# A change to a kernel

A Trainium2 kernel in Tile. Each change is traced through the code before it is run; then its result is given, and at the end why.

## The inputs

From the reference program:

~~~python
D_MODEL = 1024
BATCH = 1
SEQ = 512
DEPTH = 1
CHUNK = 64
EPS = 1e-6
POOL_WINDOWS = (2, 4, 8, 16)
POOL_WIDTH = D_MODEL
POOL_GROUP = POOL_WIDTH // len(POOL_WINDOWS)
LRU_WIDTH = D_MODEL
LRU_BLOCKS = 16
LRU_BLOCK = LRU_WIDTH // LRU_BLOCKS
CONV_WIDTH = 4
LRU_C = 8.0
SB_HEADS = 8
SB_HEAD_DIM = 128
SB_WIDTH = SB_HEADS * SB_HEAD_DIM
Q_BLOCK = 128
N_BRANCH = 3
IN_COLS = POOL_WIDTH + LRU_WIDTH + 3 * SB_WIDTH + N_BRANCH * D_MODEL
D_FF = ((8 * D_MODEL + 3 * 256 - 1) // (3 * 256)) * 256
kernel_name = "hybrid_pool_rglru_stickbreak_block"
_drawn_inputs = setup_inputs
def setup_inputs(seed: int = 0) -> dict:
    key = jax.random.key(seed)
    ks = jax.random.split(key, 24)
    f32 = jnp.float32
    nrm = lambda k, shape, s: jax.random.normal(k, shape, f32) * s
    u = jax.random.uniform(ks[13], (DEPTH, LRU_WIDTH), f32, minval=0.9, maxval=0.999)
    p = u ** (1.0 / LRU_C)
    lru_lambda = jnp.log(p) - jnp.log1p(-p)
    return {
        "x": nrm(ks[0], (BATCH, SEQ, D_MODEL), 1.0),
        "norm_mix": 1.0 + nrm(ks[1], (DEPTH, D_MODEL), 0.02),
        "w_in": nrm(ks[2], (DEPTH, D_MODEL, IN_COLS), D_MODEL ** -0.5),
        "b_gate": nrm(ks[3], (DEPTH, N_BRANCH * D_MODEL), 0.01),
        "w_pool": nrm(ks[4], (DEPTH, len(POOL_WINDOWS), POOL_GROUP, POOL_GROUP), POOL_GROUP ** -0.5),
        "pool_scale": 1.0 + nrm(ks[5], (DEPTH, POOL_WIDTH), 0.1),
        "conv_w": nrm(ks[6], (DEPTH, CONV_WIDTH, LRU_WIDTH), CONV_WIDTH ** -0.5),
        "conv_b": nrm(ks[7], (DEPTH, LRU_WIDTH), 0.01),
        "w_rg": nrm(ks[8], (DEPTH, LRU_BLOCKS, LRU_BLOCK, LRU_BLOCK), LRU_BLOCK ** -0.5),
        "b_rg": nrm(ks[9], (DEPTH, LRU_WIDTH), 0.01),
        "w_ig": nrm(ks[10], (DEPTH, LRU_BLOCKS, LRU_BLOCK, LRU_BLOCK), LRU_BLOCK ** -0.5),
        "b_ig": nrm(ks[11], (DEPTH, LRU_WIDTH), 0.01),
        "lru_lambda": lru_lambda,
        "q_norm": 1.0 + nrm(ks[14], (DEPTH, SB_HEAD_DIM), 0.02),
        "k_norm": 1.0 + nrm(ks[15], (DEPTH, SB_HEAD_DIM), 0.02),
        "w_branch": nrm(ks[16], (DEPTH, N_BRANCH, D_MODEL, D_MODEL), D_MODEL ** -0.5),
        "w_out": nrm(ks[17], (DEPTH, D_MODEL, D_MODEL), D_MODEL ** -0.5),
        "norm_ffn": 1.0 + nrm(ks[18], (DEPTH, D_MODEL), 0.02),
        "w_ffn_gate": nrm(ks[19], (DEPTH, D_MODEL, D_FF), D_MODEL ** -0.5),
        "w_ffn_up": nrm(ks[20], (DEPTH, D_MODEL, D_FF), D_MODEL ** -0.5),
        "w_ffn_down": nrm(ks[21], (DEPTH, D_FF, D_MODEL), D_FF ** -0.5),
    }
def setup_inputs(seed=0):
    import zlib
    import numpy as np
    out = dict(_drawn_inputs(seed))
    spreads = {}
    factors = {'norm_mix': 3.849,
     'b_gate': 8.0,
     'b_rg': 56.405,
     'b_ig': 48.043,
     'q_norm': 8.0,
     'k_norm': 8.0,
     'norm_ffn': 4.571,
     'conv_b': 6.204}
    for name, (base, spread) in spreads.items():
        noise = np.random.default_rng([zlib.crc32(name.encode()), seed]).standard_normal(out[name].shape)
        drawn = base * np.exp(spread * noise) if base else spread * noise
        out[name] = __import__('jax').numpy.asarray(drawn.astype(out[name].dtype))
    for name, factor in factors.items():
        out[name] = (out[name] * factor).astype(out[name].dtype)
    return out
~~~

## The kernel

This version passes the check below. Parts that the changes do not touch are left out, as marked.

~~~python
from contextlib import ExitStack
import concourse.bass as bass
import concourse.tile as tile
from concourse import mybir
from concourse.masks import make_identity
from concourse._compat import with_exitstack
F32 = mybir.dt.float32
F32R = mybir.dt.float32r
BF16 = mybir.dt.bfloat16
AF = mybir.ActivationFunctionType
ALU = mybir.AluOpType
AX = mybir.AxisListType
PSUM = bass.MemoryType.PSUM
P = 128
S = 512
D = 1024
KT = D // P
NS = S // P
DFF = 2816
NF = DFF // P
EPS = 1e-6
# ... lines 22 to 26 left out
    ("b_rg", 8), ("b_ig", 8), ("lru_lambda", 8), ("q_norm", 1), ("k_norm", 1), ("norm_ffn", 8),
]
VOFF = {}
_o = 0
for _n, _s in VEC_SIZES:
    VOFF[_n] = _o
    _o += _s
NV = _o
ZSEG = {3: (0, 512), 0: (512, 128), 2: (640, 384), 1: (1024, 256)}
ZW = 1280
WTSEG = {0: (0, 0, 4), 1: (512, 1, 3), 3: (896, 2, 2), 2: (1152, 2, 2)}
WTW = 1408
@with_exitstack
def layer_kernel(ctx: ExitStack, tc: tile.TileContext, x, xt, vecs, w_in, w_pool, w_rg, w_ig,
                 w_branch, w_out, w_fg, w_fu, w_fd, out):
    nc = tc.nc
    act = nc.scalar.activation
    dve = nc.vector
    cst = ctx.enter_context(tc.tile_pool(name="cst", bufs=1))
    wp = ctx.enter_context(tc.tile_pool(name="wp", bufs=3))
    mp = ctx.enter_context(tc.tile_pool(name="mp", bufs=8))
    specs = []
    def cols(ap, k0, nk, c0, nc_):
        return ap[k0 * P:(k0 + nk) * P, c0:c0 + nc_].rearrange("(k p) c -> p k c", p=P)
    def add_chunk256(key, ap, c0):
        specs.append((key + (0,), cols(ap, 0, 4, c0, 256), 4, 256))
        specs.append((key + (1,), cols(ap, 4, 4, c0, 256), 4, 256))
    def add_qkv(g):
        for t in range(3):
            add_chunk256(("qkv", g, t), w_in, 2048 + t * 1024 + g * 256)
    def add_gate(br, c):
# ... lines 58 to 68 stand in the diff
        add_gate(1, c)
        add_branch(1, c)
    add_qkv(1)
    for c in range(2, 4):
        add_gate(1, c)
# ... lines 74 to 83 stand in the diff
        add_chunk256(("fg", c), w_fg, c * 256)
        add_chunk256(("fu", c), w_fu, c * 256)
    for e in range(2):
        for k in range(NF // 2):
            specs.append((("fd", e, k), cols(w_fd, 2 * k, 2, e * 512, 512), 2, 512))
    ready = {}
    state = {"i": 0}
    def load_split(src, shape, name, hl_alloc, dma_only=False):
        raw = wp.tile(shape, F32, tag="raw", name="raw" + name)
        nc.sync.dma_start(raw, src)
        hi, lo = hl_alloc(name)
        def split():
            act(hi, raw, AF.Copy)
            dve.tensor_tensor(lo, raw, hi.bitcast(F32), ALU.subtract)
        if dma_only:
            return hi, lo, split
        split()
        return hi, lo
    def emit_next():
        i = state["i"]
        if i >= len(specs):
            return
        key, src, a, b = specs[i]
        state["i"] = i + 1
        ready[key] = load_split(src, [P, a, b], str(i), lambda n: (
            wp.tile([P, a, b], F32R, tag="whi", name="whi" + n),
            wp.tile([P, a, b], F32R, tag="wlo", name="wlo" + n)))
    def weights(*key):
        while key not in ready:
            emit_next()
        while len(ready) < 3 and state["i"] < len(specs):
            emit_next()
        return ready.pop(key)
    def mm3(ps, lh, ll, rh, rl, start, stop):
        nc.tensor.matmul(ps, lh, rh, start=start, stop=False)
        nc.tensor.matmul(ps, lh, rl, start=False, stop=False)
        nc.tensor.matmul(ps, ll, rh, start=False, stop=stop)
    vt = cst.tile([P, NV], F32, tag="vt", name="vt")
    nc.sync.dma_start(vt, vecs)
    def vcol(name, i=0):
        o = VOFF[name] + i
        return vt[:, o:o + 1]
    idn = cst.tile([P, P], F32, tag="idn", name="idn")
    make_identity(nc, idn)
    ones = cst.tile([P, P], F32, tag="ones", name="ones")
    nc.gpsimd.memset(ones, 1.0)
    def rsqrt(y, ms, n, sfx):
        t = cst.tile([P, n], F32, tag="rsq" + sfx, name="rsq" + sfx)
        act(t, ms, AF.Ln)
        act(t, t, AF.Exp, scale=-0.5)
        dve.tensor_tensor(y, t, t, ALU.mult)
        dve.tensor_tensor(y, y, ms, ALU.mult)
# ... lines 136 to 157 stand in the diff
            hl = slot_r(f"hl{k}")
            gcol = vcol("norm_mix", k)
# ... lines 160 to 170 stand in the diff
        make_identity(nc, idb)
        mask = cst.tile([P, P], BF16, tag="mask", name="mask")
        nc.gpsimd.memset(mask, 0.0)
        nc.gpsimd.affine_select(out=mask, in_=mask, compare_op=ALU.is_gt, fill=NEG, base=0,
                                pattern=[[-1, P]], channel_multiplier=1)
        invpos = cst.tile([P, 16], F32, tag="invpos", name="invpos")
        for i in range(16):
            nc.gpsimd.memset(invpos[:, i:i + 1], 1.0 / (i + 1))
        wth = ap1.tile([P, WTW], F32R, tag="wth", name="wth")
        wtl = ap1.tile([P, WTW], F32R, tag="wtl", name="wtl")
        zpad = slice(WTSEG[3][0], WTSEG[3][0] + P)
        nc.gpsimd.memset(wth[:, zpad].bitcast(F32), 0.0)
        nc.gpsimd.memset(wtl[:, zpad].bitcast(F32), 0.0)
        rx16 = cst.tile([P, 16], F32, tag="rx16", name="rx16")
        rx2 = cst.tile([P, 16], F32, tag="rx2", name="rx2")
# ... lines 186 to 200 stand in the diff
                dg = slot(f"dg{s}")
                dve.tensor_scalar(dg[:, 0:P], idn, rx[:, s:s + 1], None, ALU.mult)
                nc.tensor.matmul(ps[:, s * P:(s + 1) * P], ones, dg[:, 0:P], start=True, stop=True)
            dve.tensor_copy(rb, ps)
            for t in range(2):
                for j in range(2):
                    dve.tensor_copy(rx16.rearrange("p (t s j) -> p t s j", t=2, j=2)[:, t, :, j], rx)
            dve.tensor_tensor(rx2, rx16, rx16, ALU.mult)
            dve.tensor_scalar(rx2, rx2, 1.0 / HD, None, ALU.mult)
        qg = cst.tile([P, 1], F32, tag="qg", name="qg")
        dve.tensor_scalar(qg, vcol("q_norm"), QSCALE, None, ALU.mult)
        lam = vt[:, VOFF["lru_lambda"]:VOFF["lru_lambda"] + 8]
        lt = [cst.tile([P, 8], F32, tag=f"lt{i}", name=f"lt{i}") for i in range(5)]
        nlam, eb, ex, s2, acc = lt
        dve.tensor_scalar(nlam, lam, -1.0, None, ALU.mult)
        dve.tensor_tensor(ex, nlam, lam, ALU.min)
        nc.gpsimd.memset(eb, 2.718281828459045)
        nc.gpsimd.tensor_tensor(ex, eb, ex, ALU.pow)
        dve.tensor_scalar(s2, ex, 2.0, None, ALU.add)
        dve.reciprocal(s2, s2)
        dve.tensor_tensor(ex, ex, s2, ALU.mult)
        dve.tensor_tensor(s2, ex, ex, ALU.mult)
        dve.tensor_scalar(acc, s2, 1.0 / 17, 1.0 / 15, ALU.mult, ALU.add)
        for n in (13, 11, 9, 7, 5, 3, 1):
            dve.tensor_tensor(acc, acc, s2, ALU.mult)
            dve.tensor_scalar(acc, acc, 1.0 / n, None, ALU.add)
        dve.tensor_tensor(acc, acc, ex, ALU.mult)
        dve.tensor_scalar(nlam, nlam, 0.0, 0.5, ALU.max, ALU.mult)
        dve.tensor_tensor(acc, acc, nlam, ALU.add)
        cpos = cst.tile([P, 8], F32, tag="cpos", name="cpos")
# ... lines 231 to 254 stand in the diff
            for half in range(2):
                wh, wl = weights(*key, half)
                for h in range(2):
                    for s in (2 * h, 2 * h + 1):
                        ts_ = slice(s * P, (s + 1) * P)
                        for kk in range(4):
                            k = 4 * half + kk
                            mm3(pss[h][:, s % 2, :], ht[k][0][:, ts_], ht[k][1][:, ts_],
                                wh[:, kk, :], wl[:, kk, :], k == 0 and s % 2 == 0,
                                k == KT - 1 and s % 2 == 1)
                    tick(nticks)
            return pss
        ypool = []
        pool_p = {}
        pool_w = {}
        def load_pool_weights(h):
            raw = wp.tile([P, 4, 256], F32, tag="raw", name=f"rawp{h}")
            nc.sync.dma_start(raw, w_pool[2 * h:2 * h + 2].rearrange("g (k p) c -> p (g k) c", p=P))
            hi = ap1.tile([P, 4, 256], F32R, tag="lhr", name=f"wph{h}", bufs=1)
            lo = ap1.tile([P, 4, 256], F32R, tag="llr", name=f"wpl{h}", bufs=1)
# ... lines 275 to 291 stand in the diff
                dve.tensor_copy(nxt[:, 0:sh], prev[:, 0:sh])
                dve.tensor_tensor(nxt[:, sh:], prev[:, sh:], prev[:, 0:S - sh], ALU.add)
                prev = nxt
                sh *= 2
            dve.scalar_tensor_tensor(prev[:, 0:w - 1], prev[:, 0:w - 1], float(w),
                                     invpos[:, 0:w - 1], ALU.mult, ALU.mult)
            dve.scalar_tensor_tensor(u, prev, 1.0 / w, u, ALU.mult, ALU.subtract)
            ph = slot_r(f"ph{g}{j}")
            pl = slot_r(f"pl{g}{j}")
            act(ph, u, AF.Copy)
            dve.tensor_tensor(pl, u, ph.bitcast(F32), ALU.subtract)
            pool_p.setdefault(g, []).append((ph, pl))
        def pool_back(g, j):
            wh, wl = pool_w[g // 2]
            hl = pool_p[g]
            ps = paux.tile([P, S], F32, tag="aux", name=f"pps{g}{j}")
            for kk in range(2):
                k = 2 * (g % 2) + kk
                cs = slice(j * P, (j + 1) * P)
                mm3(ps, wh[:, k, cs], wl[:, k, cs], hl[kk][0], hl[kk][1], kk == 0, kk == 1)
            yh = slot_r(f"yph{g}{j}")
            yl = slot_r(f"ypl{g}{j}")
            sc = vcol("pool_scale", 2 * g + j)
# ... lines 315 to 333 stand in the diff
                gt = slot(f"gt{br}{c}{j}")
                dve.tensor_tensor(gt, pss[j], rb, ALU.mult)
# ... lines 336 to 351 stand in the diff
            nc.gpsimd.memset(raw, 0.0)
            bd = src.rearrange("(t two) i j -> two i t j", two=2)
            for two in range(2):
                q = slice(64 * two, 64 * two + 64)
                nc.sync.dma_start(raw[q, :, q], bd[two])
            hi = ap1.tile([P, 8, P], F32R, tag="lh" + nm, name="lh" + nm)
            lo = ap1.tile([P, 8, P], F32R, tag="ll" + nm, name="ll" + nm)
            act(hi, raw, AF.Copy)
            dve.tensor_tensor(lo, raw, hi.bitcast(F32), ALU.subtract)
# ... lines 361 to 366 stand in the diff
                dve.scalar_tensor_tensor(xc[:, d:], u[:, 0:S - d], vcol("conv_w", 8 * (3 - d) + ct),
                                         xc[:, d:], ALU.mult, ALU.add)
            xh = slot_r(f"xch{ct}")
            xl = slot_r(f"xcl{ct}")
            act(xh, xc, AF.Copy)
            dve.tensor_tensor(xl, xc, xh.bitcast(F32), ALU.subtract)
            lru[ct] = [xc, xh, xl]
        def lru_gates(ct):
            xc, xh, xl = lru[ct]
            res = []
            for (hi, lo), bn, nm in ((lw[0], "b_rg", "r"), (lw[1], "b_ig", "i")):
                ps = paux.tile([P, S], F32, tag="aux", name=f"lg{nm}{ct}")
                mm3(ps, hi[:, ct, :], lo[:, ct, :], xh, xl, True, True)
                t = slot(f"lt{nm}{ct}")
                act(t, ps, AF.Sigmoid, bias=vcol(bn, ct))
                res.append(t)
            r, ig = res
            dve.tensor_tensor(ig, ig, xc, ALU.mult)
            lru[ct] = [r, ig]
        def lru_tanh(cts):
            for ct in cts:
                t = slot(f"th{ct}")
                act(t, lru[ct][0], AF.Tanh, scale=cpos[:, ct:ct + 1])
                lru[ct].append(t)
        def lru_exp(cts):
            for ct in cts:
                r = lru[ct][0]
                act(r, r, AF.Exp, scale=cneg[:, ct:ct + 1])
        def lru_sqrt(cts):
            for ct in cts:
                s_ = slot(f"sq{ct}")
                act(s_, lru[ct][2], AF.Sqrt)
                lru[ct].append(s_)
        ylru = {}
        def lru_scan(ct):
            e, ix, t, s_ = lru.pop(ct)
            dve.scalar_tensor_tensor(t, e, 1.0, t, ALU.add, ALU.mult)
            dve.tensor_scalar(t, t, -1.0, 1.0, ALU.mult, ALU.add)
            dve.scalar_tensor_tensor(s_, t, 1.0, s_, ALU.add, ALU.mult)
            dve.tensor_tensor(s_, s_, ix, ALU.mult)
# ... lines 407 to 419 stand in the diff
                bg.append(lambda ct=2 * c + j, u=u: lru_conv(ct, u))
            for j in range(2):
                bg.append(lambda ct=2 * c + j: lru_gates(ct))
            if c % 2 == 1:
                cts = list(range(2 * c - 2, 2 * c + 2))
                for f in (lru_tanh, lru_exp, lru_sqrt):
# ... lines 426 to 434 stand in the diff
            rs = ap1.tile([P, 16], F32, tag="ars", name=f"ars{g}", bufs=2)
            for t in range(2):
                pss = tok_chunk(("qkv", g, t), nticks)
                for h in range(2):
                    act(qk[:, t, 2 * h:2 * h + 2, :], pss[h], AF.Copy)
                    sq = slot(f"sq{g}{t}{h}")
                    act(sq, pss[h].rearrange("p a b -> p (a b)"), AF.Square)
                    dve.tensor_reduce(ssq[:, 8 * t + 4 * h:8 * t + 4 * h + 4],
                                      sq.rearrange("p (a b) -> p a b", b=HD), AX.X, ALU.add)
            dve.tensor_tensor(ssq, ssq, rx2, ALU.mult)
            dve.tensor_scalar(ssq, ssq, EPS, None, ALU.add)
            rsqrt(rs, ssq, 16, f"q{g}")
            dve.tensor_tensor(rs, rs, rx16, ALU.mult)
            pss = tok_chunk(("qkv", g, 2), nticks)
            v = []
            for h in range(2):
                vh = slot_r(f"v{g}{h}h")
                vl = slot_r(f"v{g}{h}l")
                for i in range(2):
                    rc = rx[:, 2 * h + i:2 * h + i + 1]
                    c = slice(256 * i, 256 * i + 256)
                    act(vh[:, c], pss[h][:, i, :], AF.Copy, scale=rc)
                    dve.scalar_tensor_tensor(vl[:, c], pss[h][:, i, :], rc, vh[:, c].bitcast(F32),
                                             ALU.mult, ALU.subtract)
                v.append((vh, vl))
            return qk, v, rs
        def head_tasks(g, j, qk, v, rs):
            h = 2 * g + j
            st = {}
            def scale():
                for t in range(2):
                    blk = qk[:, t, :, j * HD:(j + 1) * HD]
                    r = rs.rearrange("p (t s j) -> p t s j", t=2, j=2)[:, t, :, j:j + 1]
                    dve.tensor_tensor(blk, blk, r.to_broadcast([P, NS, HD]), ALU.mult)
            def trans():
                for t, gcol in ((0, qg), (1, vcol("k_norm"))):
                    pt = paux.tile([P, S], F32, tag="aux", name=f"pq{h}{t}")
                    for s in range(NS):
                        nc.tensor.transpose(pt[:, s * P:(s + 1) * P],
                                            qk[:, t, s, j * HD:(j + 1) * HD], idn)
                    a = slot_r(f"qkh{h}{t}")
                    b = slot_r(f"qkl{h}{t}")
                    act(a, pt, AF.Copy, scale=gcol)
                    dve.scalar_tensor_tensor(b, pt, gcol, a.bitcast(F32), ALU.mult, ALU.subtract)
                    st[t] = (a, b)
            def scores():
# ... lines 481 to 483 left out
                for i in (3, 0, 2, 1):
                    c0, n = ZSEG[i]
                    ii = slice(i * P, (i + 1) * P)
                    w = max(n, 256)
                    mm3(z[:, c0:c0 + w], qh[:, ii], ql[:, ii], kh[:, 0:w], kl[:, 0:w], True, False)
                    nc.tensor.matmul(z[:, c0 + n - P:c0 + n], idb, mask, start=False, stop=True)
                A = ap1.tile([P, ZW], F32, tag="A", name=f"A{h}", bufs=2)
                zz = z[:, 0:ZW]
                act(A, zz, AF.Abs)
                act(A, A, AF.Exp, scale=-1.0)
                act(A, A, AF.Ln, bias=1.0)
                dve.scalar_tensor_tensor(A, zz, 0.0, A, ALU.max, ALU.add)
                for c0, n in ZSEG.values():
                    seg = A[:, c0:c0 + n][:, ::-1]
                    dve.tensor_tensor_scan(seg, ones[:, 0:1].to_broadcast([P, n]), seg, 0.0,
                                           ALU.mult, ALU.add)
                dve.tensor_tensor(A, zz, A, ALU.subtract)
                st["A"] = A
            def expw():
                A = st["A"]
                act(A, A, AF.Exp)
            def wtrans():
                A = st["A"]
                for c0, blocks in ((0, [(i, 0) for i in range(4)]),
                                   (512, [(i, 1) for i in range(1, 4)]),
                                   (1024, [(3, 3), (2, 2), (3, 2)])):
                    pt = paux.tile([P, S], F32, tag="aux", name=f"pw{h}_{c0}")
                    for n, (i, k) in enumerate(blocks):
                        zc = ZSEG[i][0] + k * P
                        nc.tensor.transpose(pt[:, n * P:(n + 1) * P], A[:, zc:zc + P], idn)
                    n = len(blocks) * P
                    act(wth[:, c0:c0 + n], pt[:, 0:n], AF.Copy)
                    dve.tensor_tensor(wtl[:, c0:c0 + n], pt[:, 0:n], wth[:, c0:c0 + n].bitcast(F32),
                                      ALU.subtract)
            def yout():
                ps = paux.tile([P, S], F32, tag="aux", name=f"py{h}")
                for n, k in enumerate((0, 1, 2, 3)):
                    c0, q0, nq = WTSEG[k]
                    vh, vl = v[k // 2]
# ... lines 523 to 531 stand in the diff
            nop = lambda: None
            bg.extend([a[0], a[1], b[0], a[2], b[1], nop, nop, a[3], nop, a[4], b[2], a[5],
                       nop, nop, b[3], nop, b[4], nop, b[5]])
        def gate_branch(br, cs):
            for c in cs:
                gts = gate_evac(br, c, chan_chunk(("gate", br, c), ht, 1))
                merge(br, c, chan_chunk(("br", br, c), ylru_hl, 1), gts)
        queue_attention(0, *qkv_group(0, 1))
        ylru_hl = [split_hl(ylru.pop(ct), f"yl{ct}") for ct in range(KT)]
        gate_branch(1, (0, 1))
# ... lines 542 to 594 stand in the diff
                t = mp.tile([P, S], F32, tag="m", name=f"x1{s}{e}")
                dve.tensor_tensor(t, ps, xr, ALU.add)
                x1[s][e] = t
                xn = scratch(f"xn{s}{e}")
                act(xn, t, AF.Square, accum_out=ssq2[:, s, e:e + 1])
                x1n[s, e] = xn
            c = slice(s, s + 1)
            dve.tensor_tensor(ms2[:, c], ssq2[:, s, 0:1], ssq2[:, s, 1:2], ALU.add)
            dve.tensor_scalar(ms2[:, c], ms2[:, c], 1.0 / D, EPS, ALU.mult, ALU.add)
            rsqrt(rs2[:, c], ms2[:, c], 1, f"b{s}")
            for e in range(2):
                dve.tensor_scalar(x1n[s, e], x1[s][e], rs2[:, c], None, ALU.mult)
        def h2_half(hf):
            hs = slice(256 * hf, 256 * hf + 256)
            for kp in range(KT // 2):
                pt = pp.tile([P, 2, 256], F32, tag="mm", name=f"pt2_{hf}{kp}")
                for i in range(2):
                    k = 2 * kp + i
                    for s in (2 * hf, 2 * hf + 1):
                        nc.tensor.transpose(pt[:, i, (s % 2) * P:(s % 2 + 1) * P],
                                            x1n[s, k // 4][:, (k % 4) * P:(k % 4 + 1) * P], idn)
                for i in range(2):
                    k = 2 * kp + i
                    gcol = vcol("norm_ffn", k)
                    hh, hl = h2[k]
                    act(hh[:, hs], pt[:, i, :], AF.Copy, scale=gcol)
                    dve.scalar_tensor_tensor(hl[:, hs], pt[:, i, :], gcol, hh[:, hs].bitcast(F32),
                                             ALU.mult, ALU.subtract)
        for s in range(NS):
            out_proj(s)
# ... lines 625 to 631 stand in the diff
                    ts_ = slice(s * P, (s + 1) * P)
                    for kk in range(2):
                        k = 2 * kc + kk
                        mm3(pss[s], lhs[k][0][:, ts_], lhs[k][1][:, ts_], wh[:, kk, :], wl[:, kk, :],
                            k == 0, k == nk - 1)
            for s in range(NS):
                finish(e, s, pss[s])
        acts = []
# ... lines 640 to 646 stand in the diff
                    hs = slice(256 * hf, 256 * hf + 256) if split else slice(0, S)
                    for half in range(2):
                        if hf == 0:
                            ww[half] = weights(nm, c, half)
                        wh, wl = ww[half]
                        for j in range(2):
                            cs = slice(j * P, (j + 1) * P)
                            for kk in range(4):
                                k = 4 * half + kk
                                mm3(pss[nm][j][:, hs], wh[:, kk, cs], wl[:, kk, cs],
                                    h2[k][0][:, hs], h2[k][1][:, hs], k == 0, k == KT - 1)
                    if split and hf == 0:
                        h2_half(1)
            for j in range(2):
                sg = scratch(f"sg{c}{j}")
                act(sg, pss["fg"][j], AF.Silu)
                dve.tensor_tensor(sg, sg, pss["fu"][j], ALU.mult)
                h = slot_r(f"ah{c}{j}")
                l = slot_r(f"al{c}{j}")
                act(h, sg, AF.Copy)
                dve.tensor_tensor(l, sg, h.bitcast(F32), ALU.subtract)
                acts.append((h, l))
        def finish_out(e, s, ps):
            o = scratch(f"o{e}{s}")
            dve.tensor_tensor(o, ps, x1[s][e], ALU.add)
            nc.sync.dma_start(out[s * P:(s + 1) * P, e * 512:(e + 1) * 512], o)
        for e in range(2):
            tok_proj("fd", e, NF, acts, finish_out)
_INS = ["x", "xt", "vecs", "w_in", "w_pool", "w_rg", "w_ig", "w_branch", "w_out",
        "w_ffn_gate", "w_ffn_up", "w_ffn_down"]
def kernel(**inputs):
# ... lines 678 to 683 left out
    lay = {n: inputs[n][0] for n in _INS if n not in ("xt", "vecs")}
    lay["xt"] = inputs["x"][0].T
    lay["vecs"] = _np.concatenate([inputs[n].reshape(-1, P) for n, _ in VEC_SIZES]).T
    arrays, args = {}, []
    for name in _INS:
        a = _np.ascontiguousarray(lay[name])
        arrays[f"in_{name}_dram"] = a
        args.append(nc.dram_tensor(f"in_{name}_dram", a.shape, _mybir.dt.from_np(a.dtype),
                                   kind="ExternalInput").ap())
    o = nc.dram_tensor("out_0_dram", (1, S, D), F32, kind="ExternalOutput").ap()
# ... lines 694 to 697 left out
~~~

## The check

Each version is built for the chip and then run in the instruction-level simulator with its race detector on. The run must end, and the outputs must be finite and agree with the reference within bounds. A version can fail by a data race, a semaphore race, a deadlock, NaN or inf, wrong values, a read of memory that it has not written, or a refusal by the build. The simulator fills memory that was never written with NaN and refuses most reads of bytes that still belong to an earlier tile. Tile gives a tile its slot at its first write; tiles of one tag take their slots in the order in which the code first writes them, while other ready work may be reordered; a deadlock over slots is found when the kernel is built.

## Change 1, to the kernel above

~~~diff
--- before.py
+++ after.py
@@ -58,11 +58,22 @@
         add_chunk256(("gate", br, c), w_in, 5120 + br * 1024 + c * 256)
     def add_branch(br, c):
         add_chunk256(("br", br, c), w_branch[br], c * 256)
-    for g in range(4):
+    def add_pool(g):
         add_chunk256(("pool", g), w_in, g * 256)
-    for c in range(4):
+    def add_lru(c):
         add_chunk256(("lru", c), w_in, 1024 + c * 256)
-        add_gate(0, c)
+    add_pool(0)
+    add_pool(1)
+    add_gate(0, 0)
+    add_pool(2)
+    add_gate(0, 1)
+    add_pool(3)
+    add_gate(0, 2)
+    add_lru(0)
+    add_branch(0, 0)
+    add_gate(0, 3)
+    for c in range(1, 4):
+        add_lru(c)
         add_branch(0, c)
     add_qkv(0)
     for c in range(2):
@@ -74,10 +85,9 @@
         add_branch(1, c)
     add_qkv(2)
     add_gate(2, 0)
-    add_gate(2, 1)
     add_qkv(3)
-    add_gate(2, 2)
-    add_gate(2, 3)
+    for c in range(1, 4):
+        add_gate(2, c)
     for c in range(4):
         add_branch(2, c)
     for c in range(NF // 2):
@@ -136,22 +146,55 @@
         dve.tensor_scalar(y, y, -0.5, 1.5, ALU.mult, ALU.add)
         dve.tensor_tensor(y, y, t, ALU.mult)
     merged = []
+    sp = ctx.enter_context(tc.tile_pool(name="sp", bufs=52))
+    pmm = ctx.enter_context(tc.tile_pool(name="pmm", bufs=3, space=PSUM))
+    def slot(name, dt=F32):
+        return sp.tile([P, S], dt, tag="s", name=name)
+    def slot_r(name):
+        return slot(name, F32R)
+    def split_hl(src, nm):
+        h = slot_r(nm + "h")
+        l = slot_r(nm + "l")
+        act(h, src, AF.Copy)
+        dve.tensor_tensor(l, src, h.bitcast(F32), ALU.subtract)
+        return h, l
+    bg = []
+    def tick(n=1):
+        for _ in range(n):
+            if bg:
+                bg.pop(0)()
+    def chan_chunk(key, rhs, nticks=0):
+        pss = [pmm.tile([P, S], F32, tag="mm", name="ps_" + "_".join(map(str, key)) + f"_{j}")
+               for j in range(2)]
+        for half in range(2):
+            wh, wl = weights(*key, half)
+            for j in range(2):
+                for kk in range(4):
+                    k = 4 * half + kk
+                    cs = slice(j * P, (j + 1) * P)
+                    mm3(pss[j], wh[:, kk, cs], wl[:, kk, cs], rhs[k][0], rhs[k][1],
+                        k == 0, k == KT - 1)
+                tick(nticks)
+        return pss
+    def merge(br, c, pss, gts):
+        for j in range(2):
+            if br == 0:
+                m = mp.tile([P, S], F32, tag="m", name=f"m{c}{j}")
+                dve.tensor_tensor(m, pss[j], gts[j], ALU.mult)
+                merged.append(m)
+            else:
+                m = merged[2 * c + j]
+                dve.tensor_tensor(gts[j], pss[j], gts[j], ALU.mult)
+                dve.tensor_tensor(m, m, gts[j], ALU.add)
     with ExitStack() as mix:
-        sp = mix.enter_context(tc.tile_pool(name="sp", bufs=52))
         ap1 = mix.enter_context(tc.tile_pool(name="ap1", bufs=1))
-        pmm = mix.enter_context(tc.tile_pool(name="pmm", bufs=3, space=PSUM))
         pz = mix.enter_context(tc.tile_pool(name="pz", bufs=1, space=PSUM))
         paux = mix.enter_context(tc.tile_pool(name="paux", bufs=2, space=PSUM))
-        def slot(name, dt=F32):
-            return sp.tile([P, S], dt, tag="s", name=name)
-        def slot_r(name):
-            return slot(name, F32R)
+        xta = ap1.tile([P, 4, S], F32, tag="qk", name="xta", bufs=1)
+        xtb = [ap1.tile([P, 2, S], F32, tag="A", name=f"xtb{i}", bufs=2) for i in range(2)]
+        xts = [xta[:, k, :] for k in range(4)] + [xtb[k // 2][:, k % 2, :] for k in range(4)]
         def load_xt(k):
-            t = slot(f"xt{k}")
-            nc.sync.dma_start(t, xt[k * P:(k + 1) * P, :])
-            return t
-        emit_next()
-        xts = [load_xt(k) for k in range(4)]
+            nc.sync.dma_start(xts[k], xt[k * P:(k + 1) * P, :])
         ht = []
         def make_h(k):
             hh = slot_r(f"hh{k}")
@@ -160,11 +203,13 @@
             act(hh, xts[k], AF.Copy, scale=gcol)
             dve.scalar_tensor_tensor(hl, xts[k], gcol, hh.bitcast(F32), ALU.mult, ALU.subtract)
             ht.append((hh, hl))
+        emit_next()
         for k in range(4):
+            load_xt(k)
             make_h(k)
         emit_next()
-        xts += [load_xt(k) for k in range(4, KT)]
         for k in range(4, KT):
+            load_xt(k)
             make_h(k)
         emit_next()
         idb = cst.tile([P, P], BF16, tag="idb", name="idb")
@@ -186,15 +231,14 @@
         rx = cst.tile([P, NS], F32, tag="rx", name="rx")
         rb = ap1.tile([P, S], F32, tag="rb", name="rb")
         def input_rms():
-            ssq = cst.tile([P, NS, 2], F32, tag="ssqa", name="ssqa")
+            ssq = cst.tile([P, NS], F32, tag="ssqa", name="ssqa")
             ms = cst.tile([P, NS], F32, tag="msa", name="msa")
-            for s in range(NS):
-                for j in range(2):
-                    t = slot(f"x{s}{j}")
-                    nc.sync.dma_start(t, x[s * P:(s + 1) * P, j * 512:(j + 1) * 512])
-                    act(t, t, AF.Square, accum_out=ssq[:, s, j:j + 1])
-            dve.tensor_tensor(ms, ssq[:, :, 0], ssq[:, :, 1], ALU.add)
-            dve.tensor_scalar(ms, ms, 1.0 / D, EPS, ALU.mult, ALU.add)
+            xa = ap1.tile([P, 2, D], F32, tag="qk", name="xa", bufs=1)
+            xb = [ap1.tile([P, D], F32, tag="A", name=f"xb{i}", bufs=2) for i in range(2)]
+            for s, t in enumerate([xa[:, 0, :], xa[:, 1, :], xb[0], xb[1]]):
+                nc.sync.dma_start(t, x[s * P:(s + 1) * P, :])
+                act(t, t, AF.Square, accum_out=ssq[:, s:s + 1])
+            dve.tensor_scalar(ms, ssq, 1.0 / D, EPS, ALU.mult, ALU.add)
             rsqrt(rx, ms, NS, "a")
             ps = paux.tile([P, S], F32, tag="aux", name="rbps")
             for s in range(NS):
@@ -231,24 +275,6 @@
         cneg = cst.tile([P, 8], F32, tag="cneg", name="cneg")
         dve.tensor_scalar(cpos, acc, 8.0, None, ALU.mult)
         dve.tensor_scalar(cneg, acc, -16.0, None, ALU.mult)
-        bg = []
-        def tick(n=1):
-            for _ in range(n):
-                if bg:
-                    bg.pop(0)()
-        def chan_chunk(key, rhs, nticks=0):
-            pss = [pmm.tile([P, S], F32, tag="mm", name="ps_" + "_".join(map(str, key)) + f"_{j}")
-                   for j in range(2)]
-            for half in range(2):
-                wh, wl = weights(*key, half)
-                for j in range(2):
-                    for kk in range(4):
-                        k = 4 * half + kk
-                        cs = slice(j * P, (j + 1) * P)
-                        mm3(pss[j], wh[:, kk, cs], wl[:, kk, cs], rhs[k][0], rhs[k][1],
-                            k == 0, k == KT - 1)
-                    tick(nticks)
-            return pss
         def tok_chunk(key, nticks=0):
             pss = [pmm.tile([P, 2, 256], F32, tag="mm", name="ps_" + "_".join(map(str, key)) + f"_{j}")
                    for j in range(2)]
@@ -275,17 +301,13 @@
             act(hi, raw, AF.Copy)
             dve.tensor_tensor(lo, raw, hi.bitcast(F32), ALU.subtract)
             pool_w[h] = (hi, lo)
-        def evac_u(ps, name, early=False):
+        def evac_u(ps, name):
             u = slot(name)
-            if early:
-                act(u, ps, AF.Copy)
-                return u
-            dve.tensor_tensor(u, ps, rb, ALU.mult)
+            act(u, ps, AF.Copy)
             return u
-        def pool_mean(g, j, u, early):
+        def pool_mean(g, j, u):
             w = 2 << g
-            if early:
-                dve.tensor_tensor(u, u, rb, ALU.mult)
+            dve.tensor_tensor(u, u, rb, ALU.mult)
             prev, sh = u, 1
             while sh < w:
                 nxt = slot(f"pw{g}{j}{sh}")
@@ -315,19 +337,13 @@
             act(yh, ps, AF.Copy, scale=sc)
             dve.scalar_tensor_tensor(yl, ps, sc, yh.bitcast(F32), ALU.mult, ALU.subtract)
             ypool.append((yh, yl))
-        for g in range(4):
-            early = g < 2
+        def pool_chunk(g):
             pss = chan_chunk(("pool", g), ht, 1)
-            us = [evac_u(pss[j], f"up{g}{j}", early) for j in range(2)]
-            if g == 0:
-                load_pool_weights(0)
-                input_rms()
-            if g == 2:
-                load_pool_weights(1)
+            us = [evac_u(pss[j], f"up{g}{j}") for j in range(2)]
             for j in range(2):
-                bg.append(lambda g=g, j=j, u=us[j], early=early: pool_mean(g, j, u, early))
+                bg.append(lambda j=j, u=us[j]: pool_mean(g, j, u))
             for j in range(2):
-                bg.append(lambda g=g, j=j: pool_back(g, j))
+                bg.append(lambda j=j: pool_back(g, j))
         def gate_evac(br, c, pss):
             gts = []
             for j in range(2):
@@ -336,16 +352,6 @@
                 act(gt, gt, AF.Sigmoid, bias=vcol("b_gate", 8 * br + 2 * c + j))
                 gts.append(gt)
             return gts
-        def merge(br, c, pss, gts):
-            for j in range(2):
-                if br == 0:
-                    m = mp.tile([P, S], F32, tag="m", name=f"m{c}{j}")
-                    dve.tensor_tensor(m, pss[j], gts[j], ALU.mult)
-                    merged.append(m)
-                else:
-                    m = merged[2 * c + j]
-                    dve.tensor_tensor(gts[j], pss[j], gts[j], ALU.mult)
-                    dve.tensor_tensor(m, m, gts[j], ALU.add)
         lw = []
         for nm, src in (("r", w_rg), ("i", w_ig)):
             raw = wp.tile([P, 8, P], F32, tag="raw", name="rawl" + nm)
@@ -361,6 +367,7 @@
             lw.append((hi, lo))
         lru = {}
         def lru_conv(ct, u):
+            dve.tensor_tensor(u, u, rb, ALU.mult)
             xc = slot(f"xc{ct}")
             dve.tensor_scalar(xc, u, vcol("conv_w", 24 + ct), vcol("conv_b", ct), ALU.mult, ALU.add)
             for d in range(1, 4):
@@ -407,13 +414,7 @@
             h = slot(f"h{ct}")
             dve.tensor_tensor_scan(h, t, s_, 0.0, ALU.mult, ALU.add)
             ylru[ct] = h
-        def split_hl(src, nm):
-            h = slot_r(nm + "h")
-            l = slot_r(nm + "l")
-            act(h, src, AF.Copy)
-            dve.tensor_tensor(l, src, h.bitcast(F32), ALU.subtract)
-            return h, l
-        for c in range(4):
+        def lru_chunk(c):
             pss = chan_chunk(("lru", c), ht, 1)
             for j in range(2):
                 u = evac_u(pss[j], f"lu{c}{j}")
@@ -426,9 +427,29 @@
                     bg.append(lambda f=f, cts=cts: f(cts))
                 for ct in cts:
                     bg.append(lambda ct=ct: lru_scan(ct))
-            gts = gate_evac(0, c, chan_chunk(("gate", 0, c), ht, 1))
-            merge(0, c, chan_chunk(("br", 0, c), ypool, 1), gts)
+        g0 = {}
+        def gate0(c):
+            g0[c] = gate_evac(0, c, chan_chunk(("gate", 0, c), ht, 1))
+        def branch0(c):
+            merge(0, c, chan_chunk(("br", 0, c), ypool, 1), g0.pop(c))
+        pool_chunk(0)
+        load_pool_weights(0)
+        input_rms()
+        pool_chunk(1)
+        gate0(0)
+        pool_chunk(2)
+        load_pool_weights(1)
+        gate0(1)
+        pool_chunk(3)
+        gate0(2)
+        lru_chunk(0)
+        branch0(0)
+        gate0(3)
+        for c in range(1, 4):
+            lru_chunk(c)
+            branch0(c)
         ysb = {}
+        ysb_hl = {}
         def qkv_group(g, nticks):
             qk = ap1.tile([P, 2, NS, 256], F32, tag="qk", name=f"qk{g}", bufs=1)
             ssq = ap1.tile([P, 16], F32, tag="assq", name=f"assq{g}", bufs=2)
@@ -523,9 +544,12 @@
                     vs = slice((k % 2) * 256 + j * HD, (k % 2) * 256 + (j + 1) * HD)
                     ws = slice(c0, c0 + nq * P)
                     mm3(ps[:, q0 * P:], vh[:, vs], vl[:, vs], wth[:, ws], wtl[:, ws], n == 0, n == 3)
-                y = slot(f"ysb{h}")
-                dve.tensor_copy(y, ps)
-                ysb[h] = y
+                if g < 2:
+                    y = slot(f"ysb{h}")
+                    dve.tensor_copy(y, ps)
+                    ysb[h] = y
+                else:
+                    ysb_hl[h] = split_hl(ps, f"ys{h}")
             return scale, trans, scores, expw, wtrans, yout
         def queue_attention(g, *qkv):
             a, b = head_tasks(g, 0, *qkv), head_tasks(g, 1, *qkv)
@@ -542,53 +566,49 @@
         queue_attention(1, *qkv_group(1, 1))
         gate_branch(1, (2, 3))
         queue_attention(2, *qkv_group(2, 1))
-        g2 = [gate_evac(2, c, chan_chunk(("gate", 2, c), ht, 1)) for c in range(2)]
+        def gate2(c, n=1):
+            return gate_evac(2, c, chan_chunk(("gate", 2, c), ht, n))
+        g2 = [gate2(0)]
         queue_attention(3, *qkv_group(3, 1))
-        g2 += [gate_evac(2, c, chan_chunk(("gate", 2, c), ht, 3)) for c in range(2, 4)]
+        for h in range(4):
+            bg.append(lambda h=h: ysb_hl.update({h: split_hl(ysb.pop(h), f"ys{h}")}))
+        g2 += [gate2(1), gate2(2, 2), gate2(3, 3)]
         tick(len(bg))
-        ysb_hl = [split_hl(ysb.pop(h), f"ys{h}") for h in range(KT)]
-        for c in range(4):
-            merge(2, c, chan_chunk(("br", 2, c), ysb_hl), g2[c])
+    mt = []
+    wo = {}
+    def load_out(e):
+        for kp in range(4):
+            raw = wp.tile([P, 2, 512], F32, tag="raw", name=f"rawo{e}{kp}")
+            nc.sync.dma_start(raw, cols(w_out, 2 * kp, 2, e * 512, 512))
+            for i in range(2):
+                wo[e, 2 * kp + i] = split_hl(raw[:, i, :], f"wo{e}{kp}{i}")
+    for c in range(4):
+        merge(2, c, chan_chunk(("br", 2, c), ysb_hl), g2[c])
+        for j in range(2):
+            mt.append(split_hl(merged[2 * c + j], f"mt{c}{j}"))
+        if c == 1:
+            load_out(0)
+    load_out(1)
     with ExitStack() as ffn:
-        sp = ffn.enter_context(tc.tile_pool(name="fp", bufs=65))
+        hp = ffn.enter_context(tc.tile_pool(name="hp", bufs=16))
         tp = ffn.enter_context(tc.tile_pool(name="tp", bufs=6))
-        pp = ffn.enter_context(tc.tile_pool(name="pp", bufs=8, space=PSUM))
-        def slot_r(name):
-            return sp.tile([P, S], F32R, tag="s", name=name)
+        pp = ffn.enter_context(tc.tile_pool(name="pp", bufs=5, space=PSUM))
         def scratch(name):
             return tp.tile([P, S], F32, tag="t", name=name)
-        def slot(name):
-            return sp.tile([P, S], F32, tag="s", name=name)
-        mt = []
-        for c in range(KT):
-            h = slot_r(f"mth{c}")
-            l = slot_r(f"mtl{c}")
-            act(h, merged[c], AF.Copy)
-            dve.tensor_tensor(l, merged[c], h.bitcast(F32), ALU.subtract)
-            mt.append((h, l))
-        wo = {}
-        for e in range(2):
-            for kp in range(4):
-                raw = wp.tile([P, 2, 512], F32, tag="raw", name=f"rawo{e}{kp}")
-                nc.sync.dma_start(raw, cols(w_out, 2 * kp, 2, e * 512, 512))
-                for i in range(2):
-                    h = slot_r(f"woh{e}{kp}{i}")
-                    l = slot_r(f"wol{e}{kp}{i}")
-                    act(h, raw[:, i, :], AF.Copy)
-                    dve.tensor_tensor(l, raw[:, i, :], h.bitcast(F32), ALU.subtract)
-                    wo[e, 2 * kp + i] = (h, l)
+        def h2_tile(name):
+            return hp.tile([P, S], F32R, tag="h", name=name)
         x1 = [[None, None] for _ in range(NS)]
         ssq2 = cst.tile([P, NS, 2], F32, tag="ssqb", name="ssqb")
         ms2 = cst.tile([P, NS], F32, tag="msb", name="msb")
         rs2 = cst.tile([P, NS], F32, tag="rsb", name="rsb")
-        h2 = [(slot_r(f"h2h{k}"), slot_r(f"h2l{k}")) for k in range(KT)]
+        h2 = [(h2_tile(f"h2h{k}"), h2_tile(f"h2l{k}")) for k in range(KT)]
         x1n = {}
         def out_proj(s):
             ts_ = slice(s * P, (s + 1) * P)
             for e in range(2):
                 xr = scratch(f"xr{s}{e}")
                 nc.sync.dma_start(xr, x[ts_, e * 512:(e + 1) * 512])
-                ps = pp.tile([P, S], F32, tag="mm", name=f"po{s}{e}")
+                ps = pmm.tile([P, S], F32, tag="mm", name=f"po{s}{e}")
                 for k in range(KT):
                     wh, wl = wo[e, k]
                     mm3(ps, mt[k][0][:, ts_], mt[k][1][:, ts_], wh, wl, k == 0, k == KT - 1)
@@ -625,7 +645,8 @@
             if s == 2:
                 h2_half(0)
         def tok_proj(key, e, nk, lhs, finish):
-            pss = [pp.tile([P, S], F32, tag="mm", name=f"po_{key}{e}{s}") for s in range(NS)]
+            pss = [(pmm if e == 1 and s < 3 else pp).tile([P, S], F32, tag="mm", name=f"po_{key}{e}{s}")
+                   for s in range(NS)]
             for kc in range(nk // 2):
                 wh, wl = weights(key, e, kc)
                 for s in range(NS):
@@ -640,7 +661,8 @@
         for c in range(NF // 2):
             pss = {}
             for nm in ("fg", "fu"):
-                pss[nm] = [pp.tile([P, S], F32, tag="mm", name=f"p{nm}{c}{j}") for j in range(2)]
+                pss[nm] = [(pmm if nm == "fg" else pp).tile([P, S], F32, tag="mm", name=f"p{nm}{c}{j}")
+                           for j in range(2)]
                 split = c == 0 and nm == "fg"
                 ww = {}
                 for hf in range(2 if split else 1):
~~~

### Trace

1. Hunks of the diff.
- Specs: the weight stream is reordered to pool 0, pool 1, gate 0, pool 2, gate 1, pool 3, gate 2, lru 0, branch 0, gate 3, then lru/branch 1 to 3. `add_gate(2, 1)` moves after `add_qkv(3)`.
- `sp` (52 slots) and `pmm` (3 banks) open outside `mix`. `slot`, `split_hl`, `tick`, `chan_chunk` and `merge` move up.
- `xts` become slices of tags "qk" (1 slot) and "A" (2 slots). `input_rms` uses `xa` and `xb` on the same tags.
- The pool loop becomes `pool_chunk(g)`, defined but not called there. The lru loop becomes `lru_chunk(c)`. Calls to both, and to `load_pool_weights`, now stand after all the definitions.
- `lru_conv` multiplies by `rb`.
- `yout` splits directly for g >= 2. Gate 2 and the `ysb` splits are reordered.
- `mt`, `wo` and `load_out` use `sp` slots. FFN has `hp` (16), `tp` (6) and `pp` (5 banks) beside `pmm`.

2. Space. Mix phase bytes per partition: sp 52*2048 = 106496; wp 9*4096 = 36864; mp 16384. ap1: qk 8192, A 2*5120 = 10240, wth and wtl 11264, rb 2048, four [P,1024] split tiles 16384, plus 256 small, which is 48384. The sum without `cst` is 208128. The mix phase holds the same pools as before, and `ssqa` shrinks from 32 to 16 bytes of data. The usable figure is about 212,800, leaving about 4,700 for `cst`. Its large printed entries are idn 512, ones 512, idb 256, mask 256 and vt; `VEC_SIZES` is partly left out, but the input shapes imply about 114 columns (456 bytes). The remaining tiles are small. The total does not grow. FFN phase: 106496 + 36864 + 16384 + 32768 + 12288 = 204800 plus `cst`, which fits. PSUM in FFN: 3 + 5 = 8 banks. In mix, `pmm` 3, `paux` 2 and the unchanged `pz` give the former total.

3. Staging. `xta` is 4*512 floats, exactly the qk tile's 2048. `xtb` is 1024 floats within the A slot's 1280. For k = 0, `load_xt(0)` writes `xta[:, 0, :]`, then `make_h(0)` reads it. For k = 3 it is the last slice of `xta`. For k = 4 to 7, `xtb[0]` and `xtb[1]` each take two slices. `xa` shares one slot with `xta`, so its first DMA needs `make_h(0..3)` finished. That work depends on loads and `hh`/`hl` slots only, so no circle arises. `act(t, t, AF.Square, accum_out=ssq[:, s:s+1])` sums 1024 elements, so `ms` from `ssq` alone is the full sum.

4. Do keys match specs? Calls run `pool_chunk(0)`, `pool_chunk(1)`, `gate0(0)`, `pool_chunk(2)`, `gate0(1)`, `pool_chunk(3)`, `gate0(2)`, `lru_chunk(0)`, `branch0(0)`, `gate0(3)`, then lru/branch pairs. That is the specs order. After `qkv_group(2)` come `gate2(0)`, `qkv_group(3)` and gates 1 to 3, which also agree.

5. Is `ypool` complete before `branch0(0)` indexes it? Each `chan_chunk(..., 1)` ticks 4 times and each `pool_chunk` queues 4 tasks. Pool 0's tasks run in `pool_chunk(1)`, pool 1's in `gate0(0)`, pool 2's in `gate0(1)`, pool 3's in `gate0(2)`. The eight entries exist. `pool_w[0]` is set before `pool_chunk(1)`, and `pool_w[1]` before `gate0(1)`. The closures take `g` from the function's own argument, so late binding does no harm.

6. What else uses the tags of `load_pool_weights`? It writes `hi = ap1.tile([P, 4, 256], F32R, tag="lhr", ..., bufs=1)` and `lo` on "llr". The lru weight block runs inline at mix level: `for nm, src in (("r", w_rg), ("i", w_ig)):` with `tag="lh" + nm`, `tag="ll" + nm`. For nm = "r" these are again "lhr" and "llr". One slot each is shared by three tiles: `wph0`, `wph1` and the r-gate tile.

7. Order of first writes on "lhr". Before: the pool loop ran inline above `lw = []`, so the order was `wph0`, `wph1`, `lhr`. After: `lw = []` and its loop keep their place, while the pool calls moved below `branch0`. The order is now `lhr`, then `wph0`, then `wph1`. The suspicion: can `lhr` be released before `wph0` is needed?

8. Last readers of `lhr`: `lru_gates(ct)` does `mm3(ps, hi[:, ct, :], lo[:, ct, :], xh, xl, True, True)` with `lw[0]` for ct = 0 to 7. The last, ct = 7, is queued by `lru_chunk(3)`. The slot is free only after it.

9. Does `lru_gates(7)` need `wph0`? It needs `lru_conv(7)`, so the PSUM result of `lru_chunk(3)`, a tile of tag "mm" in `pmm` with 3 slots. Tiles of one tag are first written in code order, so the two tiles of `branch0(0)` precede those of `lru_chunk(1)` to `lru_chunk(3)` and must be first written before them. `branch0(0)` multiplies by `ypool`, whose entries come from `pool_back(0, j)`, which reads `wh, wl = pool_w[0]`, that is `wph0` and `wpl0`. Those cannot get a slot until `lhr` and `llr` are released. The circle closes: `wph0` -> `lru_gates(7)` -> `lru_chunk(3)` -> `branch0(0)` -> `pool_back(0, 0)` -> `wph0`.

10. Could reordering of ready work escape it? No: every edge is a data dependence or the slot order of one tag. A second circle exists on "aux" (2 slots): the `pool_back` tiles are written before the `lru_gates` tiles, yet the former wait for the latter's release of `lhr`. `wph1` stands behind `wph0` on the same slot.

11. Remaining places. FFN `sp` use: `mt` 16 plus `wo` 32 is 48 of 52; `acts` needs 44, and `wo` and `mt` are last read in `out_proj`, before the FFN chunks. `h2` takes all 16 of `hp`. `tok_proj` at e = 0 takes 4 of 5 `pp` banks; at e = 1 it takes 3 of `pmm` and 1 of `pp`. `split_hl(ps, ...)` gives one PSUM input per vector op, and `lo` is written to SBUF. `ysb_hl` holds heads 4 to 7 from `yout` and 0 to 3 from the queued splits; `tick(len(bg))` drains them before `merge(2, ...)`. No further fault appears here.

12. Weighing. Space, staging, keys and FFN slots show no fault in the printed lines. The inline `lw` block now precedes the pool weights on single-slot tags "lhr"/"llr", and its release depends on the work those weights feed. This holds on every schedule and should be met while slots are allocated, before any value is computed. The forecast is a deadlock found when the kernel is built.

Verdict before the run: it deadlocks (chance of passing: 3 in 100).

### Result

The version deadlocked.

~~~text
DeadlockException: Deadlock detected!
Tile wph0_299 (needed by I-301, InstActivation from kernel.py::301) is waiting for a slot of tag 'lhr' of pool 'ap1' (bufs=1); all of that tag's slots are held by lhr_225.
Tile ps_gate_0_0_1_453 (needed by I-485, InstMatmult from kernel.py::128) is waiting for a slot of tag 'mm' of pool 'pmm' (bufs=3); all of that tag's slots are held by ps_gate_0_0_0_452, ps_pool_1_0_344, ps_pool_1_1_345.
Tile whi7_512 (needed by I-514, InstActivation from kernel.py::106) is waiting for a slot of tag 'whi' of pool 'wp' (bufs=3); all of that tag's slots are held by whi4_348, whi5_398, whi6_456.
Tile raw9_600 (needed by I-601, InstDMACopy from kernel.py::103) is waiting for a slot of tag 'raw' of pool 'wp' (bufs=3); all of that tag's slots are held by raw7_510, raw8_570, rawp0_297.
If the tiles on a line above must be live at the same time, raise bufs= for their tag or give some of them another tag.
  line 716, in kernel: with _tile.TileContext(nc) as tc:
~~~

## Trying a fix

Steps 6 to 9 found this: `wph0_299` waits for the one slot of tag 'lhr', held by `lhr_225`; the 'mm', 'whi' and 'raw' waits follow. A repair must restore pool weights before gate weights. Hoisting the calls through `gate0(2)` above `lw = []` does, keeping the new chunk order.

~~~diff
--- before.py
+++ after.py
@@ -353,4 +353,17 @@
                 gts.append(gt)
             return gts
+        g0 = {}
+        def gate0(c):
+            g0[c] = gate_evac(0, c, chan_chunk(("gate", 0, c), ht, 1))
+        pool_chunk(0)
+        load_pool_weights(0)
+        input_rms()
+        pool_chunk(1)
+        gate0(0)
+        pool_chunk(2)
+        load_pool_weights(1)
+        gate0(1)
+        pool_chunk(3)
+        gate0(2)
         lw = []
         for nm, src in (("r", w_rg), ("i", w_ig)):
@@ -428,19 +441,6 @@
                 for ct in cts:
                     bg.append(lambda ct=ct: lru_scan(ct))
-        g0 = {}
-        def gate0(c):
-            g0[c] = gate_evac(0, c, chan_chunk(("gate", 0, c), ht, 1))
         def branch0(c):
             merge(0, c, chan_chunk(("br", 0, c), ypool, 1), g0.pop(c))
-        pool_chunk(0)
-        load_pool_weights(0)
-        input_rms()
-        pool_chunk(1)
-        gate0(0)
-        pool_chunk(2)
-        load_pool_weights(1)
-        gate0(1)
-        pool_chunk(3)
-        gate0(2)
         lru_chunk(0)
         branch0(0)
~~~

All `pool_back` tasks are traced by the end of `gate0(2)`, so `lhr` and `llr` wait only for work already traced. The main risk is `sp`: in `lru_chunk(2)` the tiles are 16 of `ht`, 16 of `ypool`, 4 gates and 16 LRU tiles, exactly 52. `lru_scan` then frees `e` and `ix` before it writes `h`, so the count does not pass 52. A fault hidden in the later phases is the lesser risk. Chance of passing: 85 in 100.

The patched version passed the check.

The run confirms that the order `wph0`, `wph1`, `lhr` builds and computes right; the patched version was not run on a chip. The patch cures the fault for the check and keeps the new chunk order. It gives up no part of the change. The slot wait is turned round: the r weights now wait for the last reader of `wph1`, as they did before the change, and the block that loads the r and i weights stands after `gate0(2)`. The try's "must" is too strong: any placement that breaks the circle and fits would serve, though a second slot for each of "lhr" and "llr" would need 8192 bytes, more than the about 4,700 that step 2 leaves. Wrapping the block under `lw = []` in a function called there should also do, since it gives the same order of first writes; that form was not run. The peak of 52 slots was not tested alone.

## Why change 1 failed

The rule that decides is the check's: tiles of one tag are first written in code order, and a slot passes on only after its holder's last reader. That reader must not need a tile that waits for the holder's slot. Before the change, the inline pool loop stood above `lw = []`, so the gate weights came last and waited only for pool work, which does not read them. The tasks of pool 3 were still queued at that point; a holder's readers may be traced after the next tile as long as they do not need it.

On a chip. The build stops while the instructions are being ordered, so no program exists and nothing reaches a chip.

The trace in hindsight. The forecast was right, and by the real cause; steps 6 to 9 decided it. The recount gives 208128 bytes in the mix phase and 204800 in FFN, both without `cst`, plus 16 + 32 = 48 `sp` slots and 44 for `acts`. Step 9 takes the long way through `branch0(0)`. The build stalls already at gate 0, likely through tag "s": `yph` and `ypl` of pool 0 come before the evacuation tiles of pool 1. Step 10's "aux" circle hangs on the same wait; the repaired order removes it. The pass of the patched version supports the space and FFN checks of steps 2 and 11. Step 2 left `cst` without a full total.

To carry over. When inline blocks become functions called later, list for each tag with more tiles than slots the new order of first writes, including the blocks that stayed inline, and check that each holder's last reader does not depend on a tile that waits for the holder's slot.
